# A change to a kernel

A Trainium2 kernel in raw Bass. Each change is traced through the code before it is run; then its result is given, and at the end why.

## The inputs

From the reference program:

~~~python
D_MODEL = 1024
BATCH = 1
SEQ = 2048
DEPTH = 1
CHUNK = 64
HEAD_DIM = 64
ROPE_THETA = 10000.0
EPS = 1e-6
NEG = -1e30
MIX_W = D_MODEL
SWA_WIDTH = MIX_W // 2
SWA_Q_HEADS = SWA_WIDTH // HEAD_DIM
SWA_KV_HEADS = 2
SWA_GROUP = SWA_Q_HEADS // SWA_KV_HEADS
SWA_WINDOW = 128
SWA_WIN_CHUNKS = SWA_WINDOW // CHUNK
DIFF_WIDTH = MIX_W - SWA_WIDTH
DIFF_V_DIM = 2 * HEAD_DIM
DIFF_HEADS = DIFF_WIDTH // DIFF_V_DIM
Q_BLOCK = 128
D_FF = -(-8 * D_MODEL // (3 * 256)) * 256
IN_WIDTHS = [SWA_Q_HEADS * HEAD_DIM, SWA_KV_HEADS * HEAD_DIM, SWA_KV_HEADS * HEAD_DIM,
             DIFF_HEADS * 2 * HEAD_DIM, DIFF_HEADS * 2 * HEAD_DIM, DIFF_HEADS * DIFF_V_DIM]
IN_W = sum(IN_WIDTHS)
IN_SPLITS = [int(v) for v in np.cumsum(IN_WIDTHS)[:-1]]
kernel_name = "hybrid_swa_sink_diff_attn_block"
_drawn_inputs = setup_inputs
def setup_inputs(seed: int = 0) -> dict:
    key = jax.random.key(seed)
    ks = jax.random.split(key, 16)
    nrm = lambda k, shape, scale: jax.random.normal(k, shape, dtype=jnp.float32) * scale
    gain = lambda k, shape: 1.0 + 0.02 * jax.random.normal(k, shape, dtype=jnp.float32)
    return {
        "x": nrm(ks[0], (BATCH, SEQ, D_MODEL), 1.0),
        "w_in": nrm(ks[1], (DEPTH, D_MODEL, IN_W), D_MODEL ** -0.5),
        "swa_sinks": nrm(ks[2], (DEPTH, SWA_Q_HEADS), 1.0),
        "diff_lambda_q1": nrm(ks[3], (DEPTH, HEAD_DIM), 0.1),
        "diff_lambda_k1": nrm(ks[4], (DEPTH, HEAD_DIM), 0.1),
        "diff_lambda_q2": nrm(ks[5], (DEPTH, HEAD_DIM), 0.1),
        "diff_lambda_k2": nrm(ks[6], (DEPTH, HEAD_DIM), 0.1),
        "diff_subln": gain(ks[7], (DEPTH, DIFF_V_DIM)),
        "w_out": nrm(ks[8], (DEPTH, MIX_W, D_MODEL), MIX_W ** -0.5),
        "norm_mix_pre": gain(ks[9], (DEPTH, D_MODEL)),
        "norm_mix_post": gain(ks[10], (DEPTH, D_MODEL)),
        "norm_ffn_pre": gain(ks[11], (DEPTH, D_MODEL)),
        "norm_ffn_post": gain(ks[12], (DEPTH, D_MODEL)),
        "w_gate": nrm(ks[13], (DEPTH, D_MODEL, D_FF), D_MODEL ** -0.5),
        "w_up": nrm(ks[14], (DEPTH, D_MODEL, D_FF), D_MODEL ** -0.5),
        "w_down": nrm(ks[15], (DEPTH, D_FF, D_MODEL), D_FF ** -0.5),
    }
def setup_inputs(seed=0):
    import zlib
    import numpy as np
    out = dict(_drawn_inputs(seed))
    spreads = {}
    factors = {'swa_sinks': 8.0,
     'diff_lambda_q2': 8.0,
     'diff_subln': 3.296,
     'norm_mix_post': 3.53,
     'norm_ffn_pre': 3.402,
     'norm_ffn_post': 5.009}
    for name, (base, spread) in spreads.items():
        noise = np.random.default_rng([zlib.crc32(name.encode()), seed]).standard_normal(out[name].shape)
        drawn = base * np.exp(spread * noise) if base else spread * noise
        out[name] = __import__('jax').numpy.asarray(drawn.astype(out[name].dtype))
    for name, factor in factors.items():
        out[name] = (out[name] * factor).astype(out[name].dtype)
    return out
~~~

## The kernel

This version passes the check below. Parts that the changes do not touch are left out, as marked.

~~~python
from collections import namedtuple
from contextlib import ExitStack
import numpy as np
import concourse.bass as bass
from concourse import mybir
F32 = mybir.dt.float32
F32R = mybir.dt.float32r
BF16 = mybir.dt.bfloat16
ALU = mybir.AluOpType
ACT = mybir.ActivationFunctionType
AX = mybir.AxisListType
P = 128
S = 2048
D = 1024
TILES = S // P
KC = D // P
# ... lines 17 to 44 left out
class Banks:
    def __init__(self, banks, keys):
        self.keys = keys
        self.place = {key: n for n, key in enumerate(keys)}
# ... lines 49 to 60 left out
        self.before = {}
# ... lines 62 to 117 left out
Ends = namedtuple("Ends", "store_q turn_q hi_q lo_q ident half consts_made swa_stored v_stored stored parts split")
def proj_phase(nc, m, ps, x, w_in, g_pre, sinks, rope, swa_t, q_s, k_s, v_s):
# ... lines 120 to 152 left out
    xb = m.sb("x", [P, 2, D])
    junk = m.sb("junk", [P, D], BF16)
# ... lines 155 to 200 left out
    stored = [m.sem(f"stored{n}") for n in range(2)]
    dv_copied, masked = m.sem("dv_copied"), m.sem("masked")
    d_projected, d_parts, d_roped, d_turned, d_hi_done, d_split, d_stored = (
        {kind: m.sem(f"d{kind}_{what}") for kind in "qk"}
        for what in ("projected", "parts", "roped", "turned", "hi_done", "split", "stored"))
# ... lines 206 to 250 left out
    def sync(sp, prefetch):
# ... lines 252 to 263 left out
        def load_pieces(first, end):
            for n in range(first, end):
                _, c, at, width = pieces[n]
                if n >= RAW:
                    sp.wait_ge(w_lo_done, n - RAW + 1)
                sp.dma_start(w_raw[:, n % RAW, 0:width], w_view[c, :, at:at + width]).then_inc(w_loaded[n % RAW], 16)
        def store_swa(t):
            sp.wait_ge(o_added, 2 * SG * (t + 1))
            sp.dma_start(swa_t[:, :, t * P:(t + 1) * P], o_sum[:, t % 2, :, :]).then_inc(stored[t % 2], 16)
# ... lines 273 to 283 left out
        load_pieces(0, 4)
        load_x(1)
        load_rope(0)
        load_pieces(4, 2 * KC)
        load_x(2)
        load_rope(1)
        load_pieces(2 * KC, 3 * KC)
        for i in range(PASS):
# ... lines 292 to 298 left out
            if i == 1:
                load_pieces(3 * KC, 4 * KC)
            if attending(i - 1):
                store_v(i - 1)
            if i == TILES - 1:
                load_pieces(4 * KC, 5 * KC)
# ... lines 305 to 310 left out
    def gpsimd(pool):
# ... lines 312 to 314 left out
        def rstd_of(n):
# ... lines 316 to 319 left out
            pool_rstd(pool, rstd[:, q:q + 1], ss[:, q:q + 1], D, half[:, :], pool_step, n + 1).then_inc(rstd_ready, 1)
# ... lines 321 to 513 left out
    def vector(dve, beside):
# ... lines 515 to 526 left out
        def weights_lo(first, end):
            for n in range(first, end):
                region, c, _, width = pieces[n]
                dve.wait_ge(w_hi_done, n + 1)
                dve.scalar_tensor_tensor(w_lo[region][:, c, 0:width], w_raw[:, n % RAW, 0:width], g_col[:, c:c + 1],
                                         w_hi[region][:, c, 0:width].bitcast(F32), ALU.mult, ALU.subtract)\
                    .then_inc(w_lo_done, 1)
# ... lines 534 to 614 left out
        def add_o(t):
            q = t % 2
            for g in range(SG):
                dve.wait_ge(o_copied, SG * t + g + 1)
                if t >= 2 and g == 0:
                    dve.wait_ge(stored[q], 16 * (t // 2))
# ... lines 621 to 626 left out
        weights_lo(0, 2)
        turned_lo(0)
        scale_x(1)
        weights_lo(2, 2 * KC)
        for i in range(PASS):
# ... lines 632 to 643 left out
            if i == 1:
                weights_lo(2 * KC, 3 * KC)
# ... lines 646 to 651 left out
            if i == TILES - 1:
                weights_lo(3 * KC, 4 * KC)
            if i == TILES:
                weights_lo(FIRST["dq"] + BY_POOL, 5 * KC)
# ... lines 656 to 671 left out
    def tensor(pe):
# ... lines 673 to 683 left out
        def project(n, kind, k, region, width, done):
            q = n % 2
            b = free(kind, k)
            for c in range(KC):
# ... lines 688 to 693 left out
                for j, (lhs, rhs) in enumerate(((xt_hi, w_hi), (xt_hi, w_lo), (xt_lo, w_hi))):
# ... lines 695 to 707 left out
        def score(t):
# ... lines 709 to 711 left out
            for j in range(4):
                b = free("s", t, j)
                for h in range(2):
                    for n, stack in enumerate((q_hl, q_lh)):
# ... lines 716 to 728 left out
        def attend(t):
            pe.wait_ge(v_split, t + 1)
            slots = (0,) if t == 0 else (0, 1)
            for g in range(SG):
                b = free("o", t, g)
                for slot in slots:
                    pe.wait_ge(at_lo_done, 4 * t + 2 * g + slot + 1)
                    for n, a in enumerate((at_hi, at_lo)):
# ... lines 737 to 784 left out
    return (Phase(sync, gpsimd, scalar, vector, tensor),
            Ends(last_store, last_turn, last_hi, last_lo, ident, half, consts_made, stored, dv_stored, d_stored, d_parts, d_split))
S_SLOTS, T_SLOTS, A_SLOTS, Q_SLOTS = 5, 2, 4, 4
KINDS = {
# ... lines 789 to 792 left out
    "C": ("DVE", (-2.79,)),
# ... lines 794 to 805 left out
def attention_plan():
    tiles_in_turn = list(range(1, TILES, 2)) + list(range(TILES - 2, -1, -2))
    chunks = [-(-(t + 1) // 4) for t in tiles_in_turn]
# ... lines 809 to 817 left out
    for h in range(DH):
        for s in range(steps):
            n = chunks[s]
            part = [min(4, tiles_in_turn[s] + 1 - 4 * c) / 4 for c in range(n)]
# ... lines 822 to 830 left out
            add("C", h, s, us=0.46, after=[("E", h, s, m, c) for m in range(2) for c in range(n)])
            for c in range(n):
                combine = COMBINED_BY[c]
                add(combine, h, s, c, after=[("C", h, s)],
# ... lines 835 to 849 left out
        for kind, (engine, shifts) in KINDS.items():
# ... lines 851 to 865 left out
    return tiles_in_turn, chunks, order
def diff_attn(nc, m_, ps, ends, q_s, k_s, v_s, lambdas, mixed):
    tiles_in_turn, chunks, order = attention_plan()
    steps = len(tiles_in_turn)
# ... lines 870 to 874 left out
    def width(s, c):
        return min(4, tiles_in_turn[s] + 1 - 4 * c) * P
# ... lines 877 to 880 left out
    q_hl = m_.sb("q_hl", [P, Q_SLOTS, 2, P], F32R)
    q_lh = m_.sb("q_lh", [P, Q_SLOTS, 2, P], F32R)
    probs = m_.sb("probs", [P, 2, 2, S])
    at = m_.sb("at", [P, A_SLOTS, 4, P])
    ident, half = ends.ident, ends.half
# ... lines 886 to 903 left out
    q_loaded = [m_.sem(f"q_loaded{n}") for n in range(Q_SLOTS)]
# ... lines 905 to 912 left out
    stored = [m_.sem(f"stored{n}") for n in range(2)]
# ... lines 914 to 924 left out
        kind = COPIED_BY[c]
# ... lines 926 to 932 left out
        at = slice(4 * P * c, 4 * P * (c + 1))
        sp.dma_start(keys[h][:, :, at].bitcast(F32), k_s[:, h, :, at])\
            .then_inc(keys_loaded[c], 16)
    def load_values(sp, h, c):
        at = slice(4 * c, 4 * (c + 1))
        sp.dma_start(values[h][:, at, :], v_s[:, h, at, :]).then_inc(values_loaded[c], 16)
    def load_q(sp, h, s):
        slot, t = s % Q_SLOTS, tiles_in_turn[s]
        src = q_s[t, :, h, :, :]
        sp.dma_start(q_hl[:, slot, :, :].bitcast(F32), src).then_inc(q_loaded[slot], 16)
        sp.dma_start(q_lh[0:HD, slot, :, :].bitcast(F32), src[HD:P, :, :]).then_inc(q_loaded[slot], 16)
        sp.dma_start(q_lh[HD:P, slot, :, :].bitcast(F32), src[0:HD, :, :]).then_inc(q_loaded[slot], 16)
    def store(sp, h, s):
        row = tiles_in_turn[s] * P
        wait_apart(sp, met, (normed, h * steps + s + 1))
        sp.dma_start(mixed[row:row + P, h * VD:(h + 1) * VD], o_norm[:, s % 2, :]).then_inc(stored[s % 2], 16)
    def head(sp, h, first, last, beside):
        for s in range(steps):
            if s + Q_SLOTS < steps or not last:
                wait_apart(sp, met, (scored, h * total["S"] + ordinal["S", s, 1, chunks[s] - 1]))
                if first and tiles_in_turn[s + Q_SLOTS if s + Q_SLOTS < steps else 0] == TILES - 1:
                    sp.wait_ge(ends.stored["q"], 16 * TILES)
                if s + Q_SLOTS < steps:
                    load_q(sp, h, s + Q_SLOTS)
                else:
                    load_q(sp, h + 1, s + Q_SLOTS - steps)
            if first and s == 1:
                ends.store_q(sp)
            if first and s == 2:
                sp.wait_ge(ends.stored["k"], 16 * TILES)
                load_keys(sp, 0, 3)
            if s >= STORE_LAG:
                store(sp, h, s - STORE_LAG)
            elif not first:
                store(sp, h - 1, steps + s - STORE_LAG)
            if not last and s % 2 == 1:
                c = s // 4
                if s % 4 == 1:
                    wait_apart(sp, met, (keys_loaded[c], 16 * h + 16))
                    load_keys(sp, h + 1, c)
                else:
                    wait_apart(sp, met, (values_loaded[c], 16 * h + 16))
# ... lines 975 to 995 stand in the diff
            head(sp, h, False, False, beside)
        head(sp, DH - 1, False, True, beside)
        for s in range(steps - STORE_LAG, steps):
            store(sp, DH - 1, s)
            beside(sp, DH - 1, s + STORE_LAG)
    def lam_on_vector(dve, u):
        if u == 6:
            dve.wait_ge(lam_loaded, 64)
            dve.tensor_tensor(lam_prod[:, 0, :], lam_in[:, 0, :], lam_in[:, 1, :], ALU.mult).then_inc(lam_step, 1)
            dve.tensor_tensor(lam_prod[:, 1, :], lam_in[:, 2, :], lam_in[:, 3, :], ALU.mult).then_inc(lam_step, 1)
            dve.wait_ge(lam_step, 2)
            dve.tensor_reduce(lam_dot[:, :], lam_prod[:, :, :], AX.X, ALU.add).then_inc(lam_step, 1)
        if u == 10:
            dve.wait_ge(lam_step, 4)
            dve.scalar_tensor_tensor(neg_lam[:, :], lam_dot[:, 1:2], LAMBDA_INIT, lam_dot[:, 0:1],
                                     ALU.subtract, ALU.subtract).then_inc(lam_step, 1)
    def lam_on_scalar(act, u):
        if u == 8:
            act.wait_ge(lam_step, 3)
            act.activation(lam_dot[:, :], lam_dot[:, :], ACT.Exp).then_inc(lam_step, 1)
    def gpsimd(pool, beside):
        met = (ends.consts_made, 3)
        def perform(h, what, s, *rest):
# ... lines 1019 to 1030 left out
            elif what == "N":
# ... lines 1032 to 1036 left out
                if s >= 2 or not isinstance(h, int) or h > 0:
                    waits.append((stored[q], 16 * (h * (steps // 2) + s // 2)))
# ... lines 1039 to 1070 left out
    def vector(dve, beside):
        dve.wait_ge(lam_step, 5)
        def perform(h, what, s, *rest):
# ... lines 1074 to 1094 left out
            elif what == "C":
# ... lines 1096 to 1105 left out
            elif what == "B":
                c, = rest
                cols = slice(4 * P * c, 4 * P * c + width(s, c))
                if c == COMBINED_BY.index("B"):
# ... lines 1110 to 1128 left out
    def tensor(pe, beside):
        def perform(h, what, s, *rest):
            if what == "S":
                m, c = rest
                n, w = ordinal["S", s, m, c] - 1, width(s, c)
                if m == 0 and c == 0:
                    slot_uses = steps // Q_SLOTS
                    pe.wait_ge(q_loaded[s % Q_SLOTS], 48 * (h * slot_uses + s // Q_SLOTS + 1))
                if m == 0 and s == chunks.index(c + 1):
                    pe.wait_ge(keys_loaded[c], 16 * h + 16)
                slot_left(pe, exp_done, h, "S", n + 1 - len(S_BANKS))
                if h == 0 and n == S_SLOTS - 1:
                    pe.wait_ge(ends.parts["k"], TILES)
                b = S_BANKS[n % len(S_BANKS)]
                for j, stack in enumerate((q_hl, q_lh)):
                    last = pe.matmul(ps[:, b, 0:w], stack[:, s % Q_SLOTS, m, :],
# ... lines 1145 to 1147 left out
            elif what == "T":
# ... lines 1149 to 1152 left out
                if h == 0 and n < len(T_BANKS):
                    pe.wait_ge(ends.parts["q"], TILES)
# ... lines 1155 to 1159 left out
            elif what == "V":
# ... lines 1161 to 1163 left out
                if s == chunks.index(c + 1):
# ... lines 1165 to 1167 left out
                elif c == 0:
                    pe.wait_ge(ends.split["q"], TILES)
                for j in range(width(s, c) // P):
                    last = pe.matmul(ps[:, O_BANK, 0:VD], at[:, n % A_SLOTS, j, :],
                                     values[h][:, 4 * c + j, :],
                                     start=(c == 0 and j == 0), stop=(4 * c + j == tiles_in_turn[s]))
                last.then_inc(attended, 1)
        heads(pe, perform, "PE", beside)
    def mixed_stored(eng, tile):
        for q in range(2):
            n = DH * steps // 2
            if tile is not None:
                s = tiles_in_turn.index(tile)
                n = (DH - 1) * steps // 2 + s // 2 + 1 if s % 2 == q else 0
            if n:
                eng.wait_ge(stored[q], 16 * n)
    def all_scores_read(pe):
        pe.wait_ge(exp_done, DH * total["S"])
    return (Phase(sync, gpsimd, scalar, vector, tensor),
            HeadsEnd(prefetch, lam_on_scalar, lam_on_vector, mixed_stored, all_scores_read, chunks))
class TailMap:
    def __init__(self, nc, ident, half):
# ... lines 1190 to 1201 stand in the diff
        self.s1 = at("ff_s1", [P, 2, HT], 65536)
        self.a_hi = at("ff_a_hi", [P, 7, HT], 69632, F32R)
        self.a_lo = at("ff_a_lo", [P, 7, HT], 90112, F32R)
        self.s = [at(f"ff_s{n}", [P, HT], off) for n, off in enumerate((104448, 106496, 108544, 157696))]
        self.go = at("ff_go", [P, 7, HT], 143360)
        self.post_row = at("ff_post_row", [P, D], 83968)
        self.junk = at("ff_junk", [P, D], 88064, BF16)
        self.half = at("ff_half", [P, 4], 211968)
        self.ss = at("ff_ss", [P, 2, 4], 212000)
        self.rstd = at("ff_rstd", [P, 4], 212032)
        self.op_w_raw = at("op_w_raw", [P, 8, HT], 32768)
        self.op_x = at("op_x", [P, 2, D], 49152)
        self.op_y_norm = at("op_y_norm", [P, 2, D], 57344)
        self.op_w_hi = [at(f"op_w_hi{n}", [P, KC, HT], off, F32R) for n, off in enumerate((73728, 110592))]
        self.op_w_lo = [at(f"op_w_lo{n}", [P, KC, HT], off, F32R) for n, off in enumerate((94208, 126976))]
        self.op_mt_hi = at("op_mt_hi", [P, 2, KC, P], 143360, F32R)
# ... lines 1218 to 1224 stand in the diff
        self.op_even = [at(f"op_even{n}", [P, 2, 4, P], off) for n, off in enumerate((188416, 192512))]
        self.op_odd = at("op_odd", [P, 6, 4, P], 196608)
        self.op_junk = at("op_junk", [P, D], 208896, BF16)
        self.op_ident, self.op_half = ident, half
        self.op_sub_col = at("op_sub_col", [P, 1], 211488)
        self.op_y_ss = at("op_y_ss", [P, 2, 2], 211520)
        self.op_y_rstd = at("op_y_rstd", [P, 2], 211552)
        self.op_x_ss = at("op_x_ss", [P, 2], 211584)
        self.op_x_rstd = at("op_x_rstd", [P, 2], 211616)
class OutProj:
    SC = QA // P
    RAW = 8
    T1, T2, T3, T4, B22, B12 = range(6)
    B11, B21 = range(2)
    def __init__(self, nc, m, ps, b, heads, x, swa_t, mixed, w_out, subln, g_post, g_ffn, x_mid, hop_s):
        self.last_chunk = [n - 1 for n in heads.chunks]
        self.mixed_stored, self.heads_scored, self.last_step = heads.mixed_stored, heads.all_scores_read, TILES - 1
        self.nc, self.ps, self.b = nc, ps, b
        self.x, self.swa_t, self.mixed, self.w_out, self.subln = x, swa_t, mixed, w_out, subln
        self.g_post, self.g_ffn, self.x_mid, self.hop_s = g_post, g_ffn, x_mid, hop_s
# ... lines 1245 to 1261 left out
        self.y_squared, self.y_normed, self.pool_step = m.sem("y_squared"), m.sem("y_normed"), m.sem("pool_step")
        self.y_rstd_ready, self.x_added, self.x_squared = m.sem("y_rstd_ready"), m.sem("x_added"), m.sem("x_squared")
        self.x_rstd_ready, self.h_ready, self.h_turned = m.sem("x_rstd_ready"), m.sem("h_ready"), m.sem("h_turned")
# ... lines 1265 to 1270 left out
        self.read_out = {"y": (self.y_normed, lambda t, n: 2 * t + n + 1), "m": (self.m_lo, lambda t: t + 1),
# ... lines 1272 to 1274 left out
    def h_bank(self, k, n):
        return self.t_banks.bank("h", k, n) if k < TILES - 2 else 2 * (k - TILES + 2) + n
# ... lines 1277 to 1281 left out
    def store_x(self, sp, k):
        sp.wait_ge(self.x_added, k + 1)
        sp.dma_start(self.x_mid[k * P:(k + 1) * P, :], self.b.op_x_new[:, k % 2, :]).then_inc(self.x_stored[k % 2], 16)
# ... lines 1285 to 1287 left out
        to = self.hop_s[pair, :, :, :, n * P:(n + 1) * P]
# ... lines 1289 to 1295 left out
    def load_pieces(self, sp, first, end):
        for i in range(first, end):
            n, c = self.pieces[i]
            if i >= self.RAW:
                sp.wait_ge(self.w_lo_done, i - self.RAW + 1)
            sp.dma_start(self.b.op_w_raw[:, i % self.RAW, :], self.w_out[c * P:(c + 1) * P, n * HT:(n + 1) * HT])\
                .then_inc(self.w_loaded[i % self.RAW], 16)
    def sync_beside(self, sp, h, s):
        b = self.b
        if h < DH - 1:
            return
        if s == 1:
            with self.nc.allow_non_contiguous_dma(reason="gains by column"):
                sp.dma_start(b.op_sub_col[:, :], self.subln.rearrange("(c p) -> p c", p=P)).then_inc(self.consts_loaded, 16)
            self.load_pieces(sp, 0, 4)
        if s == 3:
            self.load_pieces(sp, 4, 8)
        if s == 5:
            sp.dma_start(b.op_mix_row[:, :], self.g_post.unsqueeze(0).broadcast_to([P, D])).then_inc(self.rows_loaded, 16)
            sp.dma_start(b.op_ffn_row[:, :], self.g_ffn.unsqueeze(0).broadcast_to([P, D])).then_inc(self.rows_loaded, 16)
        if s == 7:
            for n in range(2):
                sp.dma_start(b.op_x[:, n, :], self.x[self.rows(n), :]).then_inc(self.x_loaded[n], 16)
        if s == 11:
# ... lines 1320 to 1328 stand in the diff
        for k in range(TILES):
            if k + 2 < TILES:
                sp.wait_ge(self.swa_lo, k + 1)
                sp.wait_ge(self.m_turned, k + 1)
                self.load_in(sp, k + 2)
            if k >= 1:
                self.store_x(sp, k - 1)
                if k + 1 < TILES:
                    sp.dma_start(b.op_x[:, 1 - k % 2, :], self.x[self.rows(k + 1), :]).then_inc(self.x_loaded[1 - k % 2], 16)
            if k >= 2:
                (self.store_even if k % 2 == 0 else self.store_odd)(sp, k - 2)
            if k == 10:
                for n in range(2):
                    sp.wait_ge(self.even_stored[n], 64)
                sp.wait_ge(self.odd_stored, 64)
                for n in range(2):
                    sp.dma_start(b.hop[n][:, 1, :, :].bitcast(F32), self.hop_s[0, :, n, :, :]).then_inc(self.hop_loaded[n], 16)
            between(k)
    def split_swa(self, pool, k):
        q = k % 2
# ... lines 1349 to 1351 left out
    def y_rstd_of(self, pool, k):
# ... lines 1353 to 1355 left out
        if k >= 2:
            pool.wait_ge(self.y_normed, 2 * k - 2)
        pool.tensor_tensor(rstd, total[:, q, 0:1], total[:, q, 1:2], ALU.add).then_inc(self.pool_step, 1)
        pool.wait_ge(self.pool_step, 3 * k + 1)
        pool_rstd(pool, rstd, rstd, D, self.b.op_half[:, :], self.pool_step, 3 * k + 2).then_inc(self.y_rstd_ready, 1)
    def add_x(self, pool, k):
# ... lines 1362 to 1366 left out
        pool.wait_ge(self.y_normed, 2 * k + 2)
        pool.tensor_tensor(self.b.op_x_new[:, q, :], self.b.op_y_norm[:, q, :], self.b.op_x[:, q, :], ALU.add)\
            .then_inc(self.x_added, 1)
    def x_rstd_of(self, pool, k):
# ... lines 1371 to 1374 left out
        pool_rstd(pool, self.b.op_x_rstd[:, q:q + 1], self.b.op_x_ss[:, q:q + 1], D, self.b.op_half[:, :], self.pool_step,
# ... lines 1376 to 1384 left out
    def gpsimd_beside(self, pool, *event):
        if event == ("A", DH - 1, self.last_step - 2, 0):
# ... lines 1387 to 1422 left out
    def square_x(self, act, k):
# ... lines 1424 to 1428 left out
        act.activation(self.b.op_junk[:, :], self.b.op_x_new[:, q, :], ACT.Square, accum_out=self.b.op_x_ss[:, q:q + 1])\
            .then_inc(self.x_squared, 1)
    def copy_h(self, act, k):
        q = k // 2 % 2
        if k == 1:
            self.mixed_stored(act, None)
        for n in range(2):
            act.wait_ge(self.h_turned, 2 * k + n + 1)
            if k % 2 == 0 and k >= 4 and n == 0:
                act.wait_ge(self.even_stored[q], 32 * (k // 4))
            if k % 2 == 1 and k >= 3 and n == 0:
                act.wait_ge(self.odd_stored, 16 * (k // 2))
            to = (self.b.op_even[q][:, (self.B11, self.B21)[n], :, :] if k % 2 == 0 else
                  self.b.op_odd[:, (self.B12, self.B22)[n], :, :])
            act.activation(to, self.ps[:, self.h_bank(k, n), :].rearrange("p (c n) -> p c n", n=P), ACT.Copy)\
                .then_inc(self.h_copied, 1)
    def hop_hi_half(self, act, n, e):
        hop = self.b.hop[n]
        act.wait_ge(self.hop_loaded[n], 16)
        act.activation(hop[:, 0, 2 * e:2 * e + 2, :], hop[:, 1, 2 * e:2 * e + 2, :].bitcast(F32), ACT.Copy).then_inc(self.hop_hi, 1)
    def weights_hi(self, act, first, end):
        b = self.b
        for i in range(first, end):
            n, c = self.pieces[i]
            act.wait_ge(self.w_loaded[i % self.RAW], 16 * (i // self.RAW + 1))
            if c == self.SC:
                act.wait_ge(self.sub_scaled, 1)
            act.activation(b.op_w_hi[n][:, c, :], b.op_w_raw[:, i % self.RAW, :], ACT.Copy,
                           scale=1.0 if c < self.SC else b.op_sub_col[:, 0:1]).then_inc(self.w_hi_done, 1)
    def scalar_beside(self, act, kind, h, s, *rest):
        end = self.last_step
        if h < DH - 1:
            return
# ... lines 1462 to 1468 stand in the diff
        if (kind, s) == ("Q", end - 2):
            self.weights_hi(act, 8, 10)
        if (kind, s) == ("H", end):
            self.weights_hi(act, 10, 12)
    def scalar(self, act, between):
        b = self.b
        self.weights_hi(act, 12, 16)
        for k in range(TILES):
            if k >= 1:
                self.square_y(act, k - 1)
            if k >= 2:
                self.copy_h(act, k - 2)
            if k + 1 < TILES:
                self.hi_swa(act, k + 1)
                self.hi_mix(act, k + 1)
            if k >= 1:
                self.square_x(act, k - 1)
            if 11 <= k < 15:
                self.hop_hi_half(act, (k - 11) // 2, (k - 11) % 2)
            between(k)
        self.square_y(act, TILES - 1)
    def lo_m(self, dve, k):
        q, b = k % 2, self.b
        dve.wait_ge(self.m_hi, k + 1)
        dve.tensor_tensor(b.op_mt_lo[:, q, self.SC:KC, :],
                          self.ps[:, self.t_banks.bank("m", k), :].rearrange("p (c n) -> p c n", n=P),
                          b.op_mt_hi[:, q, self.SC:KC, :].bitcast(F32), ALU.subtract).then_inc(self.m_lo, 1)
    def norm_y(self, dve, k):
        q, b = k % 2, self.b
        dve.wait_ge(self.y_rstd_ready, k + 1)
        if k >= 2:
            dve.wait_ge(self.x_added, k - 1)
        for n in range(2):
            at = slice(n * HT, (n + 1) * HT)
            dve.scalar_tensor_tensor(b.op_y_norm[:, q, at], self.ps[:, self.y_banks.bank("y", k, n), :], b.op_y_rstd[:, q:q + 1],
                                     b.op_mix_row[:, at], ALU.mult, ALU.mult).then_inc(self.y_normed, 1)
    def norm_x(self, dve, k):
        q, b = k % 2, self.b
# ... lines 1507 to 1513 stand in the diff
        dve.wait_ge(self.h_copied, 2 * k + 1)
        dve.tensor_tensor(odd[:, self.T1, :, :], odd[:, self.B12, :, :], even[:, self.B11, :, :], ALU.subtract)\
            .then_inc(self.t_made, 1)
        dve.wait_ge(self.h_copied, 2 * k + 2)
        dve.wait_ge(self.t_made, k)
        dve.tensor_tensor(odd[:, self.T2, :, :], odd[:, self.B22, :, :], odd[:, self.T1, :, :], ALU.subtract)\
            .then_inc(self.t_made, 1)
    def hop_lo_half(self, dve, n, e):
        dve.wait_ge(self.hop_hi, 2 * n + e + 1)
        at = self.b.hop[n][:, 1, 2 * e:2 * e + 2, :]
        dve.tensor_tensor(at, at.bitcast(F32), self.b.hop[n][:, 0, 2 * e:2 * e + 2, :].bitcast(F32), ALU.subtract)\
            .then_inc(self.hop_split, 1)
    def weights_lo(self, dve, first, end):
        b = self.b
        for i in range(first, end):
            n, c = self.pieces[i]
            dve.wait_ge(self.w_hi_done, i + 1)
            if c == self.SC:
                dve.wait_ge(self.sub_scaled, 1)
            dve.scalar_tensor_tensor(b.op_w_lo[n][:, c, :], b.op_w_raw[:, i % self.RAW, :], 1.0 if c < self.SC else b.op_sub_col[:, 0:1],
                                     b.op_w_hi[n][:, c, :].bitcast(F32), ALU.mult, ALU.subtract).then_inc(self.w_lo_done, 1)
    def vector_beside(self, dve, kind, h, s, *rest):
        b, end = self.b, self.last_step
        if h < DH - 1:
            return
# ... lines 1539 to 1549 stand in the diff
        b = self.b
        self.weights_lo(dve, 12, 16)
        dve.wait_ge(self.rows_loaded, 32)
        for k in range(TILES):
            if k >= 1:
                self.norm_y(dve, k - 1)
            if k >= 3 and k % 2 == 1:
                self.first_sums(dve, k - 2)
            if k + 1 < TILES:
                self.lo_m(dve, k + 1)
            if k >= 1:
                self.norm_x(dve, k - 1)
            if 11 <= k < 15:
                self.hop_lo_half(dve, (k - 11) // 2, (k - 11) % 2)
            between(k)
        self.norm_y(dve, TILES - 1)
    def turn_m(self, pe, k):
        pe.wait_ge(self.in_loaded[k % 2], 32 * (k // 2 + 1))
        self.t_banks.free(pe, self.read_out, k, None, "m")
        for j in range(DW // P):
# ... lines 1570 to 1572 left out
    def multiply(self, pe, n, k, first=0, end=KC):
        q, b = k % 2, self.b
        if n == 0 and first == 0:
            pe.wait_ge(self.swa_lo, k + 1)
        if first == 0:
            self.y_banks.free(pe, self.read_out, k, None, "y", n)
        for c in range(first, end):
            if n == 0 and c == self.SC:
                pe.wait_ge(self.m_lo, k + 1)
            if k == 0:
                pe.wait_ge(self.w_lo_done, n * KC + c + 1)
            for j, (lhs, rhs) in enumerate(((b.op_mt_hi, b.op_w_hi), (b.op_mt_hi, b.op_w_lo), (b.op_mt_lo, b.op_w_hi))):
                last = pe.matmul(self.ps[:, self.y_banks.bank("y", k, n), :], lhs[:, q, c, :], rhs[n][:, c, :],
                                 start=(c == 0 and j == 0), stop=(c == KC - 1 and j == 2))
        if end == KC:
            last.then_inc(self.multiplied, 1)
    def turn_h(self, pe, k):
        pe.wait_ge(self.h_ready, k + 1)
        for n in range(2):
            if k < TILES - 2:
                self.t_banks.free(pe, self.read_out, k, None, "h", n)
            elif n == 0:
# ... lines 1595 to 1601 stand in the diff
        end = self.last_step
        if event == ("V", DH - 1, end - 2, self.last_chunk[end - 2]):
            self.heads_scored(pe)
            self.turn_m(pe, 0)
            self.multiply(pe, 0, 0, 0, 2)
        if event == ("T", DH - 1, end - 1, 0):
            self.multiply(pe, 0, 0, 2, 4)
        if event == ("T", DH - 1, end, 0):
            self.multiply(pe, 0, 0, 4, KC)
    def tensor(self, pe):
        for k in range(TILES):
            if k > 0:
                self.multiply(pe, 0, k)
            if k + 1 < TILES:
                self.turn_m(pe, k + 1)
            self.multiply(pe, 1, k)
            if 1 <= k < TILES - 1:
                self.turn_h(pe, k - 1)
def out_proj_and_ffn(nc, m, om, ps, ends, heads, x, swa_t, mixed, w_out, subln, g_mix, g_ffn, hop_s, x_mid, g_s, y_s, w_gate, w_up, w_down,
                     g_post, out):
# ... lines 1622 to 1641 left out
    b = TailMap(nc, ends.ident, ends.half)
    op = OutProj(nc, om, ps, b, heads, x, swa_t, mixed, w_out, subln, g_mix, g_ffn, x_mid, hop_s)
    end = TILES - 1
    hop, keep, ring, w_raw, s1 = b.hop, b.keep, b.ring, b.w_raw, b.s1
    a_hi, a_lo, s, go = b.a_hi, b.a_lo, b.s, b.go
    y1, y2, ss, rstd, half, post_row = b.y1, b.y2, b.ss, b.rstd, b.half, b.post_row
# ... lines 1648 to 1659 left out
    y_normed, x_loaded, x_added, y_scaled = (m.sem(n) for n in ("y_normed", "x_loaded", "x_added", "y_scaled"))
    last_x_loaded = m.sem("last_x_loaded")
    y_stored, y_loaded, stored, last_stored = (m.sem(n) for n in ("y_stored", "y_loaded", "stored", "last_stored"))
# ... lines 1663 to 1677 left out
    def unit_source(n):
        p, g = divmod(n, UNITS)
        if g < UP:
# ... lines 1681 to 1684 left out
            lo, hi = slice(0, HT), slice(HT, D)
# ... lines 1686 to 1704 left out
    def sync(sp):
# ... lines 1706 to 1708 left out
        def load_hop(p, i):
            sp.dma_start(hop[i][:, 1, :, :].bitcast(F32), hop_s[p, :, i, :, :]).then_inc(hop_loaded[i], 16)
# ... lines 1711 to 1729 left out
        def up(p):
            for j in range(NJ):
# ... lines 1732 to 1741 left out
                if p == 1 and j == 0:
                    sp.wait_ge(y_stored, 64)
                    load_hop(1, 6)
# ... lines 1745 to 1774 left out
        def store_rows(tile, p, h, group, rows=range(4)):
            for k in rows:
                sp.wait_ge(x_added, 4 * group + k + 1)
                sp.dma_start(out[out_rows(p, h, k), :], tile[:, k, :]).then_inc(stored, 16)
        def down(p):
            for t in range(10, DOWN - 1):
                load_step(p, t)
                if p == 0 and t == 22:
                    sp.wait_ge(*product_done(0, UP - 1))
                    load_hop(1, 2)
                    load_hop(1, 3)
# ... lines 1786 to 1793 left out
                if t == 60:
                    load_x(b.x_in, p, 1, x_loaded)
                if p == 0 and t == 64:
                    sp.wait_ge(*step_split(0, 5 * NJ - 1))
                    load_hop(1, 0)
                    load_hop(1, 1)
# ... lines 1800 to 1802 left out
                    for v in range(2):
                        load_raw(1, 0, v, u)
            store_rows(y2, p, 1, 2 * p, (0, 1))
            load_step(p, DOWN - 1)
            store_rows(y2, p, 1, 2 * p, (2, 3))
            if p == 0:
                load_hop(1, 4)
                sp.wait_ge(stored, 64)
                load_hop(1, 5)
                sp.wait_ge(*step_split(0, DOWN - 1))
                for u in range(2):
                    for v in range(2):
                        load_raw(1, 1, v, u)
        def between(k):
            if k == 8:
                sp.wait_ge(op.w_lo_done, 2 * KC)
                for u in range(2):
                    for v in range(2):
                        load_raw(0, 0, v, u)
        op.sync(sp, between)
# ... lines 1823 to 1828 stand in the diff
                load_raw(0, 1, v, u)
        op.store_even(sp, end - 1)
        sp.wait_ge(op.h_turned, 2 * TILES)
# ... lines 1832 to 1838 stand in the diff
        sp.wait_ge(op.odd_stored, 16 * TILES // 2)
        load_hop(0, 6)
        sp.dma_start(post_row[:, :], g_post.unsqueeze(0).broadcast_to([P, D])).then_inc(post_loaded, 16)
        for p in range(PAIRS):
            up(p)
            down(p)
        for k in range(4):
            sp.wait_ge(x_added, 12 + k + 1)
            sp.dma_start(out[out_rows(1, 0, k), :], y1[:, k, :]).then_inc(last_stored, 16)
        sp.wait_ge(stored, 3 * 64)
        sp.wait_ge(last_stored, 64)
    def gpsimd(pool):
        op.gpsimd(pool)
        pool.memset(half[:, :], -0.5).then_inc(consts_made, 1)
        pool.wait_ge(consts_made, 1)
        def a_of(p, j):
            n = NJ * p + j
            pool.wait_ge(gated, 4 * n + 3)
            pool.wait_ge(go_stored[S1], 16 * n)
            pool.tensor_tensor(go[:, S1, :], go[:, C12, :], go[:, C22, :], ALU.add).then_inc(go_made, 1)
# ... lines 1859 to 1866 left out
        def rstd_of(group):
            pool.wait_ge(squared, 4 * group + 4)
            if group:
                pool.wait_ge(y_normed, 4 * group)
            pool_rstd(pool, rstd[:, :], ss[:, 0, :], D, half[:, :], pool_step, group + 1).then_inc(rstd_ready, 1)
# ... lines 1872 to 1877 left out
        pool.wait_ge(y_normed, 12)
        for k in range(4):
# ... lines 1880 to 1882 left out
            pool_rstd(pool, rstd[:, k:k + 1], ss[:, 0, k:k + 1], D, half[:, 0:1], pool_step, 3 + 2 * k + 2)\
                .then_inc(rstd_ready, 1)
    def scalar(act):
# ... lines 1886 to 1944 left out
        def down_step(p, t):
# ... lines 1946 to 1949 left out
            if c == NJ - 1 and i in (0, 2, 3):
                for k in range(4):
                    act.wait_ge(y_done, 4 * (7 * p + i) + k + 1)
                    to = {0: y1[:, k, 0:HT], 2: y1[:, k, HT:D], 3: y2[:, k, HT:D]}[i]
# ... lines 1954 to 1959 left out
            if 57 <= t < 61:
                act.wait_ge(y_added, 16 * p + 4 + t - 57 + 1)
                square(y2, 2 * p, t - 57)
            if p == 0 and 59 <= t < 63:
                hop_half(1, (t - 59) // 2, (t - 59) % 2)
            if p == 1 and 69 <= t < 73:
                k = t - 69
                act.wait_ge(y_added, 16 + 8 + k + 1)
                if k == 0:
                    act.wait_ge(rstd_ready, 3)
                act.wait_ge(squared, 12 + k)
                act.activation(b.junk[:, 0:HT], y1[:, k, HT:D], ACT.Square, accum_out=ss[:, 0, k:k + 1]).then_inc(squared, 1)
        def between(k):
            if k == 12:
                hi_until(1)
            if k == end:
                hi_until(5)
        op.scalar(act, between)
        for p in range(PAIRS):
            for g in range(UP):
                j, q = divmod(g, 14)
                if j > 0 and q == 0:
# ... lines 1982 to 1991 stand in the diff
                    op.square_x(act, end)
                if p == 0 and g in (4, 6, 8, 10):
                    hop_half(0, g // 2 + 1, 0)
                    hop_half(0, g // 2 + 1, 1)
                if p == 1 and g in (2, 3, 5, 6, 9, 10):
                    i, e = ((4, 0), (4, 1), (5, 0), (5, 1), (6, 0), (6, 1))[(2, 3, 5, 6, 9, 10).index(g)]
                    hop_half(1, i, e)
            for t in range(DOWN):
                down_step(p, t)
        for k in range(4):
            act.wait_ge(y_added, 16 + 12 + k + 1)
            act.wait_ge(squared, 16 + k)
            act.activation(b.junk[:, 0:HT], y1[:, k, 0:HT], ACT.Square, accum_out=ss[:, 1, k:k + 1]).then_inc(squared, 1)
    def vector(dve):
        done = [0]
        def lo_until(n):
            while done[0] <= min(n, PAIRS * UNITS - 1):
                n_ = done[0]
                dve.wait_ge(w_hi_done, n_ + 1)
# ... lines 2011 to 2032 left out
        def s_of(p, j, x, v):
# ... lines 2034 to 2036 left out
            first, second = slice(0, HT), slice(HT, D)
# ... lines 2038 to 2095 left out
        def norm(y, group, k):
# ... lines 2097 to 2099 left out
            dve.scalar_tensor_tensor(y[:, k, :], y[:, k, :], rstd[:, k:k + 1], post_row[:, :], ALU.mult, ALU.mult)\
                .then_inc(y_normed, 1)
        def add_x(y, x, group, k):
            dve.wait_ge(x_loaded, 64 * group + 64)
            dve.wait_ge(y_normed, 4 * group + k + 1)
# ... lines 2105 to 2112 left out
        def down_step(p, t):
            if t in (0, 1):
                up_slot(p, NJ - 1, 14 + t)
            if 4 * NJ <= t < 4 * NJ + 4:
                k = t - 4 * NJ
                dve.wait_ge(y_copied, 12 * p + 8 + k + 1)
                add_bank(y2[:, k, HT:D], 4 + k).then_inc(y_added, 1)
            if t in (5 * NJ, 5 * NJ + 1):
                for k in range(2 * (t - 5 * NJ), 2 * (t - 5 * NJ) + 2):
                    dve.wait_ge(y_done, 4 * (7 * p + 4) + k + 1)
                    dve.tensor_copy(y2[:, k, 0:HT], ps[:, k, :]).then_inc(y_added, 1)
            if t in (6 * NJ, 6 * NJ + 1):
                for k in range(2 * (t - 6 * NJ), 2 * (t - 6 * NJ) + 2):
                    dve.wait_ge(y_done, 4 * (7 * p + 5) + k + 1)
                    add_bank(y1[:, k, HT:D], 4 + k).then_inc(y_added, 1)
# ... lines 2128 to 2144 left out
            if t in (63, 65, 69, 71):
                norm(y2, 2 * p, (63, 65, 69, 71).index(t))
            if t in (64, 68, 70, 72):
                add_x(y2, b.x_in, 2 * p, (64, 68, 70, 72).index(t))
# ... lines 2149 to 2163 left out
        for p in range(PAIRS):
            for g in range(UP):
# ... lines 2166 to 2191 left out
                if p == 1 and g in (2, 3, 5, 6, 9, 10):
                    i, e = ((4, 0), (4, 1), (5, 0), (5, 1), (6, 0), (6, 1))[(2, 3, 5, 6, 9, 10).index(g)]
# ... lines 2194 to 2208 left out
    def tensor(pe):
        def multiply_up(p, j, q):
# ... lines 2211 to 2237 left out
            for c in range(4):
                at = slice(c * P, (c + 1) * P)
                for x_, (w, h) in enumerate(((a_hi, 0), (a_hi, 1), (a_lo, 0))):
# ... lines 2241 to 2244 left out
        def multiply_down(p, t):
# ... lines 2246 to 2248 left out
            for k in range(4):
# ... lines 2250 to 2262 left out
                for x_, (g, w) in enumerate(((a_hi, a_hi), (a_hi, a_lo), (a_lo, a_hi))):
# ... lines 2264 to 2270 left out
        def multiply_last(p, first):
            for k in range(4):
                for t in range(first, DOWN):
# ... lines 2274 to 2277 left out
                    for x_, (g, w) in enumerate(((a_hi, a_hi), (a_hi, a_lo), (a_lo, a_hi))):
# ... lines 2279 to 2294 left out
def hybrid_block(nc, x, w_in, sinks, lambda_q1, lambda_k1, lambda_q2, lambda_k2, subln, w_out, g_mix_pre, g_mix_post,
                 g_ffn_pre, g_ffn_post, w_gate, w_up, w_down, rope, out):
    def scratch(name, shape):
        return nc.dram_tensor(name, shape, F32, kind="Internal").ap()
# ... lines 2299 to 2303 left out
    x_mid = scratch("x_mid", (S, D))
    hop_s = scratch("hop_s", (2, P, 7, KC // 2, HT))
    g_s = scratch("g_s", (2, 7, FC // 2, P, HT))
    y_s = scratch("y_s", (4, P, D))
    with ExitStack() as ctx:
        pm, hm = Memory(nc, ctx, "pp", PROJ_PLACES), Memory(nc, ctx, "da", HEADS_PLACES)
        om, m = Memory(nc, ctx, "op"), Memory(nc, ctx, "ff")
        ps = m.psum()
        proj, ends = proj_phase(nc, pm, ps, x, w_in, g_mix_pre, sinks, rope, swa_t, q_s, k_s, v_s)
        heads, heads_end = diff_attn(nc, hm, ps, ends, q_s, k_s, v_s, [lambda_q1, lambda_k1, lambda_q2, lambda_k2], mixed)
        over = [semaphore for semaphore in pm.semaphores if semaphore is not ends.consts_made]
        for semaphore in over:
            nc.release_semaphore(semaphore)
        tail, op = out_proj_and_ffn(nc, m, om, ps, ends, heads_end, x, swa_t, mixed, w_out, subln, g_mix_post, g_ffn_pre,
                                    hop_s, x_mid, g_s, y_s, w_gate, w_up, w_down, g_ffn_post, out)
        def pe_beside(pe, *event):
            if event == ("S", 0, 1, 1, 0):
                ends.turn_q(pe)
            op.tensor_beside(pe, *event)
        def act_beside(act, *event):
            if event == ("E", 0, 0, 1, 0):
                ends.hi_q(act)
            op.scalar_beside(act, *event)
        def dve_beside(dve, *event):
            if event == ("R", 0, 1, 1, 0):
                ends.lo_q(dve)
            op.vector_beside(dve, *event)
        def pool_beside(pool, *event):
            if event == ("N", 1, 0):
                first, kept, last = over[0].num, ends.consts_made.num, over[-1].num
# ... lines 2334 to 2362 left out
        m.semaphores += [ends.consts_made, *hm.semaphores, *om.semaphores]
# ... lines 2364 to 2374 left out
def kernel(**inputs):
# ... lines 2376 to 2380 left out
    for name in ('w_gate', 'w_up'):
        laid_out[name] = laid_out[name].reshape(KC, P, FC, P).transpose(2, 1, 0, 3).reshape(FC, P, D)
    laid_out['w_down'] = laid_out['w_down'].reshape(FC // 2, 2, P, 2, D // 2).transpose(3, 0, 2, 1, 4)\
        .reshape(2, FC // 2, P, D)
# ... lines 2385 to 2391 left out
    args.append(nc.dram_tensor("out_0_dram", (S, D), _mybir.dt.float32, kind="ExternalOutput").ap())
    hybrid_block(nc, *args)
    r = _run(nc, [arrays], core_ids=[0])
    return r.results[0]["out_0_dram"].reshape(1, S, D)
~~~

## The check

Each version is built for the chip and then run in the instruction-level simulator with its race detector on. The run must end, and the outputs must be finite and agree with the reference within bounds. A version can fail by a data race, a semaphore race, a deadlock, NaN or inf, wrong values, a read of memory that it has not written, or a refusal by the build. The simulator fills memory that was never written with NaN and refuses most reads of bytes that still belong to an earlier tile.

## Change 1, to the kernel above

~~~diff
--- before.py
+++ after.py
@@ -975,21 +975,21 @@
                     load_values(sp, h + 1, c)
             beside(sp, h, s)
     def prefetch(sp, u):
-        if u == 4:
+        if u == 3:
             for q in ends.swa_stored + ends.v_stored:
                 sp.wait_ge(q, 16 * TILES // 2)
             for n, vec in enumerate(lambdas):
                 sp.dma_start(lam_in[:, n, :], vec.unsqueeze(0).broadcast_to([P, HD])).then_inc(lam_loaded, 16)
-            for c in range(4):
-                load_values(sp, 0, c)
+        if u in (4, 8, 12, 13):
+            load_values(sp, 0, (4, 8, 12, 13).index(u))
         if u in (6, 10, 14):
             c = (u - 6) // 4
             sp.wait_ge(ends.stored["k"], 16 * 4 * (c + 1))
             load_keys(sp, 0, c)
-        for s in range(Q_SLOTS):
-            if u == tiles_in_turn[s] + 4:
-                sp.wait_ge(ends.stored["q"], 16 * (tiles_in_turn[s] + 1))
-                load_q(sp, 0, s)
+        if u in (5, 7, 9, 11):
+            s = (u - 5) // 2
+            sp.wait_ge(ends.stored["q"], 16 * (tiles_in_turn[s] + 1))
+            load_q(sp, 0, s)
     def sync(sp, beside):
         head(sp, 0, True, False, beside)
         for h in range(1, DH - 1):
@@ -1190,12 +1190,12 @@
         def at(name, shape, offset, dt=F32):
             return nc.alloc_sbuf_tensor_at(name, shape, dt, offset=MAP_BASE + offset)
         self.hop = [at(f"ff_hop{n}", [P, 2, 4, HT], off, F32R) for n, off in
-                    enumerate((0, 16384, 110592, 126976, 176128, 159744, 192512))]
+                    enumerate((0, 16384, 110592, 126976, 159744, 176128, 192512))]
         self.keep = at("ff_keep", [P, FC // 2, HT], 0)
         self.y_back = at("ff_y_back", [P, 4, D], 110592)
         self.x_back = at("ff_x_back", [P, 4, D], 126976)
-        self.x_in = at("ff_x_in", [P, 4, D], 176128)
-        self.y2 = at("ff_y2", [P, 4, D], 159744)
+        self.x_in = at("ff_x_in", [P, 4, D], 159744)
+        self.y2 = at("ff_y2", [P, 4, D], 176128)
         self.y1 = at("ff_y1", [P, 4, D], 192512)
         self.w_raw = at("ff_w_raw", [P, 2, 2, 2, D], 32768)
         self.ring = at("ff_ring", [P, 16, HT], 32768)
@@ -1218,7 +1218,7 @@
         self.op_mt_lo = at("op_mt_lo", [P, 2, KC, P], 151552, F32R)
         self.op_swa_in = at("op_swa_in", [P, 2, QA // P, P], 159744)
         self.op_mix_in = at("op_mix_in", [P, 2, DW], 163840)
-        self.op_h_row = at("op_h_row", [P, D], 167936)
+        self.op_h_row = [at("op_h_row", [P, D], 167936)] * (TILES - 1) + [at("op_last_h_row", [P, D], 83968)]
         self.op_mix_row = at("op_mix_row", [P, D], 172032)
         self.op_x_new = at("op_x_new", [P, 2, D], 176128)
         self.op_ffn_row = at("op_ffn_row", [P, D], 184320)
@@ -1320,9 +1320,10 @@
             self.load_in(sp, 0)
         if s == 12:
             self.load_in(sp, 1)
+            self.load_pieces(sp, 8, 10)
+        if s == 13:
+            self.load_pieces(sp, 10, 12)
         if s == self.last_step:
-            self.load_pieces(sp, 8, 12)
-        if s == self.last_step + 1:
             self.load_pieces(sp, 12, 16)
     def sync(self, sp, between):
         b = self.b
@@ -1462,7 +1463,7 @@
         if kind == "E" and rest == (1, self.last_chunk[s]):
             if 8 <= s:
                 self.weights_hi(act, s - 8, s - 7)
-            if s == end - 1:
+            if s == end - 2:
                 self.hi_swa(act, 0)
             if s == end:
                 self.hi_mix(act, 0)
@@ -1507,7 +1508,7 @@
         dve.wait_ge(self.x_rstd_ready, k + 1)
         if k >= 1:
             dve.wait_ge(self.h_turned, 2 * k)
-        dve.scalar_tensor_tensor(b.op_h_row[:, :], b.op_x_new[:, q, :], b.op_x_rstd[:, q:q + 1], b.op_ffn_row[:, :],
+        dve.scalar_tensor_tensor(b.op_h_row[k][:, :], b.op_x_new[:, q, :], b.op_x_rstd[:, q:q + 1], b.op_ffn_row[:, :],
                                  ALU.mult, ALU.mult).then_inc(self.h_ready, 1)
     def first_sums(self, dve, k):
         odd, even = self.b.op_odd, self.b.op_even[k // 2 % 2]
@@ -1539,11 +1540,12 @@
         if (kind, s) == ("C", 8):
             dve.wait_ge(self.consts_loaded, 16)
             dve.tensor_scalar(b.op_sub_col[:, :], b.op_sub_col[:, :], 1.0 - LAMBDA_INIT, None, ALU.mult).then_inc(self.sub_scaled, 1)
-        if kind == "C" and s > 8:
+        if kind == "C" and 8 < s < end - 2:
             self.weights_lo(dve, s - 9, s - 8)
         if (kind, s) == ("P", end - 2):
-            self.weights_lo(dve, 7, 8)
+            self.weights_lo(dve, 3, 4)
             self.lo_m(dve, 0)
+            self.weights_lo(dve, 4, 8)
         if (kind, s) == ("P", end - 1):
             self.weights_lo(dve, 8, 12)
     def vector(self, dve, between):
@@ -1595,7 +1597,7 @@
                 pe.wait_ge(self.y_normed, 2 * k + 2)
             for j in range(4):
                 at = (4 * n + j) * P
-                last = pe.transpose(self.ps[:, self.h_bank(k, n), j * P:(j + 1) * P], self.b.op_h_row[:, at:at + P],
+                last = pe.transpose(self.ps[:, self.h_bank(k, n), j * P:(j + 1) * P], self.b.op_h_row[k][:, at:at + P],
                                     self.b.op_ident[:, :])
             last.then_inc(self.h_turned, 1)
     def tensor_beside(self, pe, *event):
@@ -1823,6 +1825,9 @@
         sp.wait_ge(op.multiplied, 2 * TILES)
         load_hop(0, 2)
         load_hop(0, 3)
+        sp.wait_ge(op.y_normed, 2 * TILES)
+        sp.wait_ge(op.h_turned, 2 * (TILES - 1))
+        load_hop(0, 4)
         op.store_x(sp, end)
         for u in range(2):
             for v in range(2):
@@ -1832,7 +1837,6 @@
         for n in range(2):
             sp.wait_ge(op.x_stored[n], 16 * TILES // 2)
         sp.wait_ge(op.even_stored[0], 32 * TILES // 4)
-        load_hop(0, 4)
         load_hop(0, 5)
         op.store_odd(sp, end)
         sp.wait_ge(op.even_stored[1], 32 * TILES // 4)
@@ -1982,10 +1986,11 @@
                     up_slot(p, j - 1, 14)
                 if p == 0 and g == 2:
                     hop_half(0, 2, 1)
-                    op.copy_h(act, end - 1)
                 if p == 0 and g == 5:
                     op.copy_h(act, end)
                 up_slot(p, j, q)
+                if p == 0 and g == 2:
+                    op.copy_h(act, end - 1)
                 hi_until(UNITS * p + g + 6)
                 if p == 0 and g == 1:
                     hop_half(0, 2, 0)
~~~

### Trace

1. The hunks in order:
 - `prefetch`: lambda loads and the `swa_stored`/`v_stored` waits move from u=4 to u=3. Values load at u=4, 8, 12, 13, and queries at u=5, 7, 9, 11.
 - `TailMap`: `hop[4]`/`hop[5]` and `x_in`/`y2` swap offsets 176128 and 159744. `op_h_row` becomes a list whose last entry is at 83968.
 - `sync_beside`: pieces 8-9 load at s=12, 10-11 at s=13, 12-15 at s=15.
 - `scalar_beside`: `hi_swa(0)` moves to the E event of step 13.
 - `norm_x` and `turn_h`: both index `op_h_row[k]`.
 - `vector_beside`: the C range is cut, and the P event of step 13 does pieces 3 and 4-7 around `lo_m`.
 - Tail `sync`: `load_hop(0, 4)` moves earlier behind two waits.
 - Tail `scalar`: `copy_h(end - 1)` follows `up_slot`.

2. Queries. `tiles_in_turn` begins 1, 3, 5, 7, so the old condition `u == tiles_in_turn[s] + 4` gave u=5, 7, 9, 11. The new condition gives the same u and s = (u-5)//2 = 0, 1, 2, 3, with the same `ends.stored["q"]` waits. Nothing changes there.

3. Values and lambdas. Every `load_values` still follows the full `swa_stored` and `v_stored` waits on the same SP queue, and c runs 0, 1, 2, 3. Could the wait at u=3 stand ahead of the last store it needs? The caller lines and `HEADS_PLACES` are left out, so this stays undecided and the verdict does not rest on it.

4. The swap of places. A hop is 2·4·512·4 = 16384 bytes. `hop[4]` = `x_in` = 159744..176128 and `hop[5]` = `y2` = 176128..192512, so each pair still shares its bytes as before. Pair 1's loads of hops 4 and 5 keep the waits of `store_rows` and `stored` 64.

5. The `hop[4]` load for pair 0. The DMA writes the upper half, 167936..176128, which is `op_h_row` and `op_mix_row`. `sp.wait_ge(op.y_normed, 2 * TILES)` closes the row's last reader, `norm_y(15)`. `h_turned` 30 closes the reads of the shared h row up to k=14, and k=15 lives at 83968. The lower half, 159744..167936, is `op_swa_in` and `op_mix_in`, whose users precede `multiplied` 32. This access is ordered.

6. The `hop[5]` load. Its upper half, 184320..192512, is `op_ffn_row` and `op_even[0]`. Its lower half is `op_x_new`. The retained waits are `h_turned` 32, `x_stored` and `even_stored[0]` 128. They cover all three.

7. The last h row at 83968..88064 lies in `op_w_hi[0]` (73728..90112), chunks 5 and 6. Can `norm_x(15)` overwrite weights still in use? It waits `x_rstd_ready` 16, which follows `x_added` 16, `y_normed` 32 and so all the multiplies. The list has 15+1 entries, so index 15 exists. `post_row` at 83968 is loaded after SP's `h_turned` 32. `a_hi` ends exactly at 83968. No overlap in time.

8. New early wait on `h_turned` 30 in tail sync. It now stands before `load_raw(0, 1, ...)`. In the old scalar code, `copy_h(end - 1)` at g=2 preceded `hi_until(8)`, while block j=1 starts at unit 14. ACT's rounding of that block therefore came after the same turn, so no cycle shows through ACT. The PE placement and the banks of `up_slot` 2 are left out, so the reordered `copy_h` cannot be decided.

9. Pieces on the DVE, before the change. `last_step` = 15. `kind == "C" and s > 8` covers s=9..15, pieces 0..6. P of step 13 adds piece 7, P of step 14 adds 8..11, and `vector` adds 12..15. Total: 16 increments of `w_lo_done`, one per piece.

10. The same after the change. `8 < s < end - 2` is 8 < s < 13, so s=9, 10, 11, 12 with `weights_lo(s - 9, s - 8)` gives pieces 0, 1, 2, 3. `attention_plan` adds one C event per (h, s). P of step 13 then calls `weights_lo(3, 4)`, which is piece 3 a second time, followed by 4..7. The count is 4+1+4+4+4 = 17. Does a guard skip the repeated piece? The loop is `for i in range(first, end)` with only `w_hi_done` i+1 = 4 as a wait, so the instruction is issued twice.

11. Who else touches those bytes? Piece 3 is read from `op_w_raw[:, 3, :]`, since RAW is 8. Piece 11 uses slot 11 % 8 = 3. SP at s=13 runs `load_pieces(10, 12)`, and for i=11 it waits `w_lo_done >= 4`. The first execution of piece 3, at C of step 12, supplies the fourth increment. SP may then issue the DMA into slot 3. The second DVE read of slot 3 waits `w_hi_done` 4 only, already met. It has no wait on `w_loaded[3]` reaching 32, and the DMA has no wait that includes this second read. Neither side orders the other.

12. Is there an indirect order? SP's store waits at s=13 concern `normed` of step 13 - `STORE_LAG`, an earlier step, not DVE's P event of step 13. A schedule that makes the read early would not supply an ordering edge.

13. The extra count spreads. For i=12, SP waits `w_lo_done >= 5`. The duplicate supplies the fifth increment, so the DMA into slot 4 may start while piece 4 is still unread by DVE. Pieces 13, 14 and 15 are each released one piece early as well. The PE wait `n * KC + c + 1` for k=0 is likewise satisfied one piece early from c=4 on. In addition, the second write of `op_w_lo[0][:, 3, :]` can meet PE's read in `multiply(0, 0, 2, 4)`, whose wait of 4 the first execution already met.

14. `hi_swa(0)` at E of step 13: `load_in(sp, 0)` is issued at s=11, earlier on SP. Its own wait line is left out.

15. Ranking. The repeated piece 3 is certain in the instruction stream. It leaves `w_raw` slot 3 read by DVE and written by DMA with no ordering, and releases later slots too early. Wrong values could follow, but the unordered access comes first. The forecast is a data race reported on the raw weight ring or on `op_w_lo[0]`.

Verdict before the run: it fails with a data race (chance of passing: 6 in 100).

### Result

The version failed with a data race.

~~~text
RaceCondition: Single-core race (core 0)
READ(op_w_raw_146) without proper synchronization with prior op WRITE(op_w_raw_146) that updates op_w_loaded3 to 32, but this READ only waited on op_w_loaded3 >= 16. The prior op is SDMA packets on HWDGE queue of SP (qSPDynamicHW) engines 0,1,2,3,4,5,6,7,8,9,10,11,12,13,14,15 (#477 on engine 0).
Prior Instruction I-1112 :  SP DMACopy wait:S[op_w_lo_done]>=4 out=[dt.float32@op_w_raw_146_set+1536:[[4096, 128], [1, 512]]] in=[dt.float32@in_w_out_dram_set+393728:[[1024, 128], [1, 512]]] queue=qSPDynamicHW mode=Copy oob_is_err=True cce_op=AluOpType.bypass single_packet=False ant_dge_precooked=True  update:S[op_w_loaded3]+=16
Current Instruction I-13057 : DVE TensorScalarPtr wait:S[op_w_hi_done]>=4 out=[dt.float32r@op_w_lo0_151_set+1536:[[4096, 128], [1, 512]]] in=[dt.float32@op_w_raw_146_set+1536:[[4096, 128], [1, 512]], 1, dt.float32@op_w_hi0_149_set+1536:[[4096, 128], [1, 512]]] op0=AluOpType.mult reverse0=False op1=AluOpType.subtract reverse1=False apply_transpose=False is_tensor_scalar_addr=False is_scalar_tensor_tensor=True is_tensor_tensor_scan=False negate_second_output=False  update:S[op_w_lo_done]++1
~~~

## Trying a fix

Steps 10 and 11 of the trace found this fault. I-13057 is the repeated piece 3 at the P event of step 13, with `w_hi_done` 4. I-1112 is piece 11's DMA, released by `w_lo_done` 4, which takes `op_w_loaded3` to 32. The repeat has to go; the one at C of step 12 stays, since the load at s=13 waits for it.

~~~diff
--- before.py
+++ after.py
@@ -1544,5 +1544,4 @@
             self.weights_lo(dve, s - 9, s - 8)
         if (kind, s) == ("P", end - 2):
-            self.weights_lo(dve, 3, 4)
             self.lo_m(dve, 0)
             self.weights_lo(dve, 4, 8)
~~~

The DVE now handles pieces 0 to 3 at C, 4 to 7 and 8 to 11 at P, and 12 to 15 in `vector`: 16 increments in piece order, so each slot is freed only after its own read. What may have been hidden is a deadlock, as SP at s=15 now waits for `w_lo_done` 8, or a fault in the left-out PE order around the moved `copy_h(end - 1)`. Both look less likely than a pass. Chance of passing: 80 in 100.

The patched version passed the check.

The run confirms that without the repeated call the 16 counted splits pass the check, and that the feared deadlock at SP's s=15 wait does not arise; the patched version was not run on a chip. The patch cures the fault and gives up only the second call at P. The code shows another place: a C range `8 < s < end - 3` with the call `weights_lo(dve, 3, 4)` at P kept, though SP's s=13 wait would then rest on P of step 13 (not run). The other hunks are not proven one by one.

## Why change 1 failed

The deciding rule, that a read needs an ordering with the write, is the message's; the counts are the code's. Before the change each piece had one split, so the increment that released a slot came from that slot's last reader.

A chip is exposed too. The Trainium skill's page on DMA says that DMA engines do not wait on semaphores; the issuing sequencer waits before dispatch. Its overview says that engines synchronize only through semaphores. If piece 11's data lands first, `op_w_lo[0]` chunk 3 takes the wrong raw weights (not run). The surplus count also lets SP's waits for pieces 12 to 15 be met one piece early.

The trace in hindsight. Steps 10 and 11 decided it, and they hold. The patched version settles the doubts of steps 3, 8 and 14, which rested on left-out lines: the earlier lambda waits, the reordered `copy_h` and the earlier `hi_swa(0)` stand in it and pass the check. The further effects in step 13, slots 4 to 7 released early and the second write of `op_w_lo[0][:, 3, :]` against PE's read, come from the same repeated call; the message names neither, and the patched version has neither.

To carry over. When a change redistributes numbered work over events and one semaphore counts it, list the item numbers that each event issues and check that each appears once, because a repeated item can reread a slot that is already released, and it lets each later wait on that count be met one item early.
